# A change to a kernel

A Trainium2 kernel in raw Bass. Each change is traced through the code before it is run; then its result is given, and at the end why.

## The inputs

From the reference program:

~~~python
D_MODEL = 1024
BATCH = 1
SEQ = 2048
DEPTH = 2
DEC_BATCH = 8
DEC_SEQ = 1
PAST_LEN = 2048
PAGE_SIZE = 128
N_HEADS = 16
HEAD_DIM = 64
N_KV_HEADS = 4
Q_PER_KV = N_HEADS // N_KV_HEADS
IDX_HEADS = 8
IDX_DIM = 64
IDX_SCALE = (IDX_HEADS * IDX_DIM) ** -0.5
TOPK_MAX = 256
ROPE_THETA = 500000.0
ROPE_FRACTION = 4
Q_BLOCK = 128
ATTN_SIZES = (N_HEADS * HEAD_DIM, N_KV_HEADS * HEAD_DIM, N_KV_HEADS * HEAD_DIM,
              IDX_HEADS * IDX_DIM, IDX_DIM, IDX_HEADS)
ATTN_PROJ = sum(ATTN_SIZES)
ATTN_SPLITS = tuple(int(s) for s in np.cumsum(ATTN_SIZES)[:-1])
D_RNN = D_MODEL
RG_BLOCKS = 8
RG_BLOCK_W = D_RNN // RG_BLOCKS
CONV_W = 4
RG_C = 8.0
N_GROUPS = 4
EXPERTS_PER_GROUP = 8
N_EXPERTS = N_GROUPS * EXPERTS_PER_GROUP
TOPK_IN_GROUP = 2
D_EXPERT = 256
MOE_BLOCK = 128
N_ATTN = (DEPTH + 1) // 2
N_REC = DEPTH // 2
EPS = 1e-6
kernel_name = 'dsa_rglru_hier_moe_adaln_step'
~~~

The reference program's inputs, by name, type and shape:

~~~text
x_prompt: float32 [1, 2048, 1024]
x_sample: float32 [8, 1, 1024]
cache_k: float32 [1, 160, 128, 4, 64]
cache_v: float32 [1, 160, 128, 4, 64]
cache_kidx: float32 [1, 160, 128, 64]
state_h: float32 [1, 8, 1024]
state_conv: float32 [1, 8, 3, 1024]
page_table: int32 [8, 16]
c_prompt: float32 [1, 1024]
c_sample: float32 [8, 1024]
ada_w: float32 [2, 1024, 6144]
ada_b: float32 [2, 6144]
norm_mix_g: float32 [2, 1024]
norm_ffn_g: float32 [2, 1024]
norm_final_g: float32 [1024]
attn_w_in: float32 [1, 1024, 2120]
attn_w_out: float32 [1, 1024, 1024]
rec_w_in: float32 [1, 1024, 2048]
rec_conv_w: float32 [1, 4, 1024]
rec_conv_b: float32 [1, 1024]
rec_w_a: float32 [1, 8, 128, 128]
rec_b_a: float32 [1, 1024]
rec_w_x: float32 [1, 8, 128, 128]
rec_b_x: float32 [1, 1024]
rec_lambda: float32 [1, 1024]
rec_w_out: float32 [1, 1024, 1024]
moe_w_group: float32 [2, 1024, 4]
moe_b_group: float32 [2, 4]
moe_w_expert: float32 [2, 1024, 32]
moe_b_expert: float32 [2, 32]
moe_w1: float32 [2, 32, 1024, 512]
moe_w2: float32 [2, 32, 256, 1024]
~~~

## The kernel

This version passes the check below. Parts that the changes do not touch are left out, as marked.

~~~python
import math
from contextlib import ExitStack
import concourse.bass as bass
import numpy as np
from concourse import mybir
F32 = mybir.dt.float32
BF16 = mybir.dt.bfloat16
I32 = mybir.dt.int32
ALU = mybir.AluOpType
ACT = mybir.ActivationFunctionType
AX = mybir.AxisListType
P = 128
D = 1024
KC = D // P
SEQ = 2048
NT = SEQ // P
# ... lines 17 to 20 left out
H, DH, NKV = 16, 64, 4
GQ = H // NKV
IH, IDIM = 8, 64
IDX_SCALE = float((IH * IDIM) ** -0.5)
TOPK = 256
ROT = DH // 4
# ... lines 27 to 35 left out
NB = -(-(2 * NTOK) // BLK) + NE
NPAIR = -(-NB // 2)
MIN_BLOCKS = 2 * -(-(2 * NTOK) // (2 * BLK))
NBR = 2 * NPAIR + 2
# ... lines 40 to 45 stand in the diff
        self.whole_run, self.pool_dma = whole_run, pool_dma
    def __enter__(self):
        return self
    def __call__(self, name):
# ... lines 50 to 71 left out
def two_by_two(eng, body):
    with eng.Fori(0, NT // 2) as j:
        body(j * 2, 0, P)
        body(j * 2 + 1, 1, P)
    body(NT, 0, NS)
def with_next(eng, body):
    body(0, 0, P, P)
    body(1, 1, P, P)
    with eng.Fori(1, NT // 2 - 1) as j:
        body(j * 2, 0, P, P)
        body(j * 2 + 1, 1, P, P)
    body(NT - 2, 0, P, P)
    body(NT - 1, 1, P, NS)
    body(NT, 0, NS, 0)
def rows_of(prompt, sample, t, rows):
    return prompt[bass.ds(t * P, P)] if rows == P else sample[0:NS]
def phase_modulation(nc, T):
    with ExitStack() as ctx, Semaphores(nc, T["whole_run"]) as sems:
        def sb(name, shape, dt=F32):
            return ctx.enter_context(nc.sbuf_tensor("modulation_" + name, shape, dt))
# ... lines 92 to 99 left out
        pair = T["V1"][:, :, :, :].rearrange("p t n d -> p (t n d)").rearrange("p (u k c) -> p u k c", u=2, k=KC)
        slab = [pair[:, 0], pair[:, 1], T["KT"][:, :, :].rearrange("p n s -> p (n s)").rearrange("p (k c) -> p k c", k=KC), slab3[:, :, :]]
# ... lines 102 to 111 left out
        with nc.Block() as block:
# ... lines 113 to 125 left out
            def _(pool):
# ... lines 127 to 131 left out
                pool.affine_select(out=ident[:, :], in_=ident[:, :], compare_op=ALU.not_equal, fill=1.0,
# ... lines 133 to 186 left out
def load_modulation(eng, T, l, chunk, prompt_tile, sample_tile, sem):
    for half in range(2):
        cols = slice(half * 512, half * 512 + 512)
        eng.dma_start(prompt_tile[:, cols], T["mods"][l, chunk * 2 + half, 0:1, :].broadcast_to([P, 512])).then_inc(sem, 16)
        eng.dma_start(sample_tile[0:NS, cols], T["mods"][l, chunk * 2 + half, 1:1 + NS, :]).then_inc(sem, 16)
def phase_project(nc, T):
    with ExitStack() as ctx, Semaphores(nc, T["whole_run"], ("out_done0", "out_done1")) as sems:
        def sb(name, shape, dt=F32):
            return ctx.enter_context(nc.sbuf_tensor("project_" + name, shape, dt))
# ... lines 196 to 204 left out
        rope = sb("rope", [P, NT + 1, 2 * ROT])
# ... lines 206 to 221 left out
        with nc.Block() as block:
            @block.sync
            def _(sp):
                load_modulation(sp, T, 0, 1, gain[:, 0], gain[:, 1], mod_in)
                load_modulation(sp, T, 0, 0, shift[:, 0], shift[:, 1], mod_in)
                sp.dma_start(rope[:, 0:NT], T["rope"][0:SEQ].rearrange("(t p) r -> p t r", p=P)).then_inc(mod_in, 16)
                sp.dma_start(rope[0:NS, NT], T["rope"][SEQ:SEQ + NS]).then_inc(mod_in, 16)
# ... lines 229 to 234 left out
            def _(pool):
                pool.memset(V1[:, :, :, DH:P], 1.0).then_inc(v_copied, 1)
# ... lines 237 to 242 left out
                def store(t, b, rows):
                    pool.wait_ge(roped, t + 1)
                    if rows == P:
                        pool.tensor_copy(V1[:, bass.ds(t, 1), :, 0:DH],
                                         proj[:, b:b + 1, C_V:C_QI].rearrange("p a (n d) -> p a n d", d=DH)).then_inc(v_copied, 1)
# ... lines 248 to 261 left out
                pool.wait_ge(v_copied, 1 + NT)
                for b in range(2):
                    pool.wait_ge(out_done[b], 16 * 6 * (NT // 2 + 1 - b))
            @block.scalar
            def _(act):
# ... lines 267 to 275 left out
                def keep_keys(t):
                    act.wait_ge(k_turned, 2 + t + 1)
                    act.activation(KT[:, :, bass.ds(t * P, P)], psK[:, 0:2, :], ACT.Copy).then_inc(kT_copied, 1)
                    for half in range(2):
                        act.activation(kiT[half * DH:(half + 1) * DH, bass.ds(t * P, P)], psK[0:DH, 2, :],
# ... lines 281 to 301 left out
            def _(dve):
# ... lines 303 to 315 left out
                def body(t, b, rows, ahead):
# ... lines 317 to 319 left out
                    for c0, nh, r0 in ((0, H + NKV, 0), (C_QI, IH + 1, H + NKV)):
                        head = proj[0:rows, b, c0:c0 + nh * DH].rearrange("p (h d) -> p h d", d=DH)
# ... lines 322 to 336 left out
            def _(pe):
# ... lines 338 to 348 left out
                def turn_keys(t, b):
# ... lines 350 to 353 left out
                    pe.transpose(psK[0:DH, 2, :], proj[:, b, C_KI:C_WI], ident[:, :]).then_inc(k_turned, 1)
# ... lines 355 to 369 left out
def cum(per, t):
    return sum(per[:t])
def phase_attend(nc, T):
    with ExitStack() as ctx, Semaphores(nc, T["whole_run"], ("y_out",)) as sems:
        def sb(name, shape, dt=F32):
            return ctx.enter_context(nc.sbuf_tensor("attend_" + name, shape, dt))
# ... lines 376 to 378 left out
        KTb = sb("KTb", [P, NKV // 2, SEQ], BF16)
        w_out = sb("w_out", [P, KC, D])
        gate = sb("gate", [P, D])
        identb4 = sb("identb4", [P, GQ, P], BF16)
        causal = sb("causal", [P, P])
        q_rows = sb("q_rows", [P, D])
# ... lines 385 to 391 stand in the diff
        count = sb("count", [P, 1])
        step = sb("step", [P, 1], I32)
        cand = sb("cand", [P, 1], I32)
        balance = sb("balance", [P, 1])
        other = sb("other", [P, 1], I32)
        passed = sb("passed", [P, SEQ], BF16)
        hide = sb("hide", [P, SEQ], BF16)
# ... lines 399 to 404 stand in the diff
        oT = sb("oT", [P, KC, P])
        total = sb("total", [P, KC, P])
        x = sb("x", [P, D])
        y = sb("y", [P, D])
        big = ctx.enter_context(nc.psum_tensor("attend_big", [P, 4, 512], F32))
        aux = ctx.enter_context(nc.psum_tensor("attend_aux", [P, 2, 512], F32))
        turned = aux[:, :, :].rearrange("p a (k q) -> p (a k) q", q=P)
        po = ctx.enter_context(nc.psum_tensor("attend_po", [P, 2, 512], F32))
        (const_in, q_in, qi_in, x_in, q_turned, qT_ready, qTb_ready, qi_turned, qiT_ready, unit_filled, maxed, negmax_done,
         diag_done, dotted, relud, summed, scaled, hidden, st_filled, exped, pv_done, o_copied, o_normed,
         projected, y_copied, y_done, y_out, consts, spare) = (sem(n) for n in (
             "const_in", "q_in", "qi_in", "x_in", "q_turned", "qT_ready", "qTb_ready", "qi_turned", "qiT_ready", "unit_filled",
             "maxed", "negmax_done", "diag_done", "dotted", "relud", "summed", "scaled", "hidden", "st_filled",
# ... lines 418 to 424 stand in the diff
        I = [IH * c for c in CUTS]
        S = [NKV * (t + 1) for t in TILE]
        PIECES = 37
        def steps():
            return range(-3, NT + 1)
        def there(m):
            return 0 <= m < NT
        def slots(i):
            return S[i] // 2 if there(i) else 1
        def share_of(n, s, first, last):
            if not first <= s < last:
                return range(0)
            s, of = s - first, last - first
# ... lines 438 to 445 stand in the diff
                return range(0)
            weight = [1] if n == 1 else [2 if k < middle(i) else 1 for k in range(n - 1)] + [0]
            if n > 8:
                weight[n - 2] = 0
            done, of = sum(weight[:s]), sum(weight)
            return range(PIECES * done // of, PIECES * (done + weight[s]) // of)
        def normal_at(i, s):
            if middle(i) <= 2:
                return range(5) if s == min(1, middle(i)) else range(0)
# ... lines 455 to 460 stand in the diff
            h = 2 * j + half
            earlier = k - 1 if half else k - 2 * CUTS[m] + 1
            return h, slice(512 * c, min(512 * c + 512, L[m])), earlier
        def all_chosen(m):
            return L[m] <= TOPK
        def by_act(m):
            return L[m] >= 1024
        def asked_of(m):
            return 31 * sum(by_act(k) for k in range(m))
        def rows_of_half(half):
            return slice(half * DH, half * DH + DH)
        threshold = cand[:, 0:1].bitcast(F32)
        def rows_at(m):
            return slice(TILE[m] * P, TILE[m] * P + P)
        with nc.Block() as block:
            @block.sync
            def _(sp):
# ... lines 478 to 484 left out
                for i in steps():
                    if there(i + 3) and i + 3 > 0:
# ... lines 487 to 489 left out
                    if there(i + 2) and i + 2 > 0:
# ... lines 491 to 493 left out
                    if there(i - 1):
# ... lines 495 to 497 left out
            def _(pool):
                pool.memset(causal[:, :], 0.0).then_inc(consts, 1)
                pool.wait_ge(consts, 1)
                pool.affine_select(out=causal[:, :], in_=causal[:, :], compare_op=ALU.is_ge, fill=MASKED,
                                   base=0, pattern=[[-1, P]], channel_multiplier=1).then_inc(consts, 1)
                for n in range(GQ):
# ... lines 504 to 520 stand in the diff
                        pool.wait_ge(st_filled, sum(S[:m - 1]))
                    for half in range(2):
                        pool.drain()
                        pool.tensor_copy(half_hide[rows_of_half(half), m % 2, half, 0:L[m]], hide[rows_of_half(half), 0:L[m]]).then_inc(split_done, 1)
                def spread_maxima(m):
                    pool.wait_ge(crossed, 2 * (m + 1))
                    for half in range(2):
                        r = rows_of_half(1 - half)
                        pool.drain()
                        pool.tensor_tensor(half_bias[r, m % 2, half, :, :], identb4[r, 0:1, (1 - half) * DH:(2 - half) * DH].broadcast_to([DH, H, DH]),
                                           othermax[r, :].rearrange("p (h a) -> p h a", a=1).broadcast_to([DH, H, DH]), ALU.mult).then_inc(diag_done, 1)
                def residual(m):
# ... lines 533 to 537 left out
                    pool.wait_ge(x_in, 16 * (m + 1))
                    pool.tensor_tensor(y[:, :], y[:, :], x[:, :], ALU.add).then_inc(y_done, 1)
                    pool.wait_ge(y_done, m + 1)
                    pool.sem_inc(spare, 1)
# ... lines 542 to 551 stand in the diff
                        spread_maxima(i + 1)
                    if there(i - 1):
                        residual(i - 1)
                    if there(i + 2):
                        narrow(i + 2)
                pool.wait_ge(y_out, 16 * NT)
# ... lines 558 to 564 stand in the diff
                        act.wait_ge(st_filled, g + 1)
                        act.wait_ge(pv_done, g + 1)
                        act.activation(PT[:, g % 4, :], big[:, g % 4, :], ACT.Exp).then_inc(exped, 1)
                def copy_out(i, j):
                    for n in range(2):
                        act.wait_ge(pv_done, 4 + sum(S[:i]) + (j + 1) * S[i] // 2 - (1 - n))
                        heads = po[:, n, :].rearrange("p (h q) -> p h q", q=P)
                        at = (2 * j + n) * GQ // 2
                        for half in range(2):
                            for dst, a in ((oT, 0), (total, DH)):
                                act.activation(dst[half * DH:(half + 1) * DH, at:at + GQ // 2, :],
                                               heads[a:a + DH, half:GQ:2, :], ACT.Copy).then_inc(o_copied, 1)
                def take_projection(i):
                    for half in range(2):
# ... lines 579 to 581 left out
                        act.activation(y[:, half * 512:half * 512 + 512], aux[:, half, :], ACT.Copy).then_inc(y_copied, 1)
                def take_index_queries(m):
                    act.wait_ge(qi_turned, m + 1)
                    act.activation(qiT[:, :, :], aux[:, 0, :].rearrange("p (k q) -> p k q", q=P), ACT.Copy).then_inc(qiT_ready, 1)
                def rectify(m, pair):
                    for k in (2 * pair, 2 * pair + 1):
                        n = sum(I[:m]) + k
                        h, keys, earlier = piece(m, k)
                        act.wait_ge(dotted, n + 1)
                        act.wait_ge(summed, n + 1)
                        act.activation(relu[:, k % 4, 0:keys.stop - keys.start], aux[:, k % 2, 0:keys.stop - keys.start], ACT.Relu).then_inc(relud, 1)
                def weigh(m, r):
                    act.wait_ge(asked, asked_of(m) + r + 1)
                    act.activation(passed[:, 0:L[m]], score[:, m % 2, 0:L[m]], ACT.Sign, bias=threshold,
                                   accum_out=balance[:, :]).then_inc(balanced, 1)
                def take_queries(m):
                    act.wait_ge(q_turned, m + 1)
                    for half in range(2):
                        for r in range(2):
                            src = turned[half * DH:(half + 1) * DH].rearrange("p (j r c) q -> p r j c q", r=2, c=2)
                            dst = qT[r * DH:(r + 1) * DH, m % 3].rearrange("p (j c f) q -> p f j c q", c=2, f=2)
                            act.activation(dst[:, half], src[:, r], ACT.Copy, scale=DH ** -0.5).then_inc(qT_ready, 1)
                for i in steps():
# ... lines 605 to 611 stand in the diff
                                take_projection(i - 1)
                            if there(i):
# ... lines 614 to 637 stand in the diff
                        dve.drain()
                        if m:
                            dve.wait_ge(diag_done, 2 * m)
                        for half in range(2):
                            dve.tensor_copy(othermax[rows_of_half(1 - half), :], negmax[rows_of_half(half), :]).then_inc(crossed, 1)
                def normalise(i, part):
                    dve.wait_ge(o_copied, 16 * (i + 1))
                    if part < 4:
                        dve.reciprocal(total[:, 2 * part:2 * part + 2, :], total[:, 2 * part:2 * part + 2, :])
                    else:
                        dve.drain()
                        dve.tensor_tensor(oT[:, :, :], oT[:, :, :], total[:, :, :], ALU.mult).then_inc(o_normed, 1)
                def scale_weights(m):
                    dve.wait_ge(qi_in, 16 * (m + 1))
                    dve.tensor_scalar(wi[:, :], qi_rows[:, 512:520], IDX_SCALE, None, ALU.mult).then_inc(scaled, 1)
                    dve.drain()
                def add_up(m, pair):
                    n0 = sum(I[:m])
                    for k in (2 * pair, 2 * pair + 1):
                        h, keys, earlier = piece(m, k)
                        dst, part = score[:, m % 2, keys], relu[:, k % 4, 0:keys.stop - keys.start]
                        dve.wait_ge(relud, n0 + k + 1)
                        if h == 0:
                            dve.tensor_scalar(dst, part, wi[:, 0:1], None, ALU.mult).then_inc(summed, 1)
                        else:
                            dve.wait_ge(summed, 4 + n0 + earlier + 1)
                            dve.scalar_tensor_tensor(dst, part, wi[:, h:h + 1], dst, ALU.mult, ALU.add).then_inc(summed, 1)
                    if 2 * pair + 2 == I[m]:
                        dve.drain()
                        dve.tensor_tensor(score[:, m % 2, L[m] - P:L[m]], score[:, m % 2, L[m] - P:L[m]], causal[:, :], ALU.add)
                def counted(m, bound, op):
                    dve.drain()
                    dve.tensor_scalar(passed[:, 0:L[m]], score[:, m % 2, 0:L[m]], bound, 0.0, op, ALU.add, accum_out=count[:, :])
                    dve.drain()
                def search_with_act(m, r):
# ... lines 673 to 677 left out
                    elif r < 32:
                        bit = 31 - r
                        dve.wait_ge(balanced, asked_of(m) + r)
                        dve.tensor_scalar(step[:, :], balance[:, :], 2 * TOPK - 1.0 - L[m], float(1 << bit), ALU.is_lt, ALU.mult)
# ... lines 682 to 706 left out
                def search(m, r):
                    if r > 32:
                        finish_search(m, r - 33)
                    elif all_chosen(m):
                        return
                    elif by_act(m):
                        search_with_act(m, r)
                    elif r == 32:
                        return
                    elif r == 0:
                        counted(m, 0.0, ALU.is_ge)
                        dve.tensor_scalar(step[:, :], count[:, :], TOPK - 0.5, -1.0, ALU.is_lt, ALU.mult)
                        dve.drain()
                        dve.tensor_scalar(cand[:, :], step[:, :], 1 << 30, None, ALU.bitwise_xor)
                    else:
                        bit = 31 - r
                        counted(m, threshold, ALU.is_ge)
                        dve.tensor_scalar(step[:, :], count[:, :], TOPK - 0.5, float(1 << bit), ALU.is_lt, ALU.mult)
                        dve.drain()
                        dve.scalar_tensor_tensor(cand[:, :], step[:, :], (1 << bit) >> 1, cand[:, :],
                                                 ALU.bitwise_xor, ALU.bitwise_xor)
                def finish_search(m, part):
                    w = L[m]
                    out, at = hide[:, 0:w], score[:, m % 2, 0:w]
                    if all_chosen(m):
# ... lines 732 to 745 stand in the diff
                    elif part == 1:
                        dve.drain()
                        dve.tensor_tensor_scan(passed[:, 0:w], out, out, count[:, 0:1], ALU.add, ALU.bypass)
                    elif part == 2:
                        dve.drain()
                        dve.scalar_tensor_tensor(out, passed[:, 0:w], 0.0, out, ALU.is_gt, ALU.mult)
                    else:
                        dve.drain()
                        dve.scalar_tensor_tensor(out, at, threshold, out, ALU.is_lt, ALU.add)
                        dve.drain()
# ... lines 756 to 777 stand in the diff
                def biased(i, k):
                    n, b = place_of(i, k)
                    g = sum(S[:i]) + k
                    pe.wait_ge(exped, g + 1)
                    bank = big[:, g % 4, :].rearrange("p (a q) -> p a q", a=GQ)
                    keys = slice(b * P, (b + 1) * P)
                    for half in range(2):
                        pe.matmul(bank[:, :, half * DH:half * DH + DH], half_hide[:, i % 2, half, keys],
                                  half_bias[:, i % 2, half, n * GQ:(n + 1) * GQ, :].rearrange("p a q -> p (a q)"), start=(half == 0), stop=False)
                def scored_by_keys(i, k):
                    n, b = place_of(i, k)
                    g = sum(S[:i]) + k
                    r = slice(n % 2 * DH, n % 2 * DH + DH)
                    pe.matmul(big[:, g % 4, :], KT[r, n // 2, b * P:(b + 1) * P],
                              qT[r, i % 3, n // 2 * GQ:(n // 2 + 1) * GQ, :].rearrange("p a q -> p (a q)"),
                              start=False, stop=True).then_inc(st_filled, 1)
                def with_values(i, k):
                    n, b = place_of(i, k)
                    g = sum(S[:i]) + k
                    pe.wait_ge(exped, 4 + g + 1)
# ... lines 798 to 813 stand in the diff
                        pe.wait_ge(y_copied, 2 * i)
                    else:
                        pe.wait_ge(const_in, 16 * (KC + 2))
                    pe.wait_ge(o_normed, i + 1)
                    for half in range(2):
                        for k in range(KC):
                            last = pe.matmul(aux[:, half, :], oT[:, k, :], w_out[:, k, half * 512:half * 512 + 512],
                                             start=(k == 0), stop=(k == KC - 1))
                        last.then_inc(projected, 1)
                def aux_is_read(i):
                    pe.wait_ge(maxed, 2 + sum(U[:max(i + 2, 0)]))
                    if i > 0:
                        pe.wait_ge(y_copied, 2 * i)
                def turn_index_queries(m):
                    pe.wait_ge(qi_in, 16 * (m + 1))
                    aux_is_read(m - 3)
                    if m:
                        pe.wait_ge(relud, sum(I[:m]))
                    for k in range(IH // 2):
                        last = pe.transpose(aux[:, 0, k * P:(k + 1) * P], qi_rows[:, k * P:(k + 1) * P], ident[:, :])
                    last.then_inc(qi_turned, 1)
                def index(m, pair):
                    n0 = sum(I[:m])
                    for k in (2 * pair, 2 * pair + 1):
                        h, keys, earlier = piece(m, k)
                        r = slice(h % 2 * DH, h % 2 * DH + DH)
# ... lines 840 to 843 left out
                        pe.matmul(aux[:, k % 2, 0:keys.stop - keys.start], qiT[r, h // 2, :], kiT[r, keys], start=True, stop=True).then_inc(dotted, 1)
                def turn_queries(m):
                    pe.wait_ge(q_in, 16 * (m + 1))
                    aux_is_read(m - 2)
                    pe.wait_ge(relud, sum(I[:m + 2]))
# ... lines 849 to 851 left out
                for i in steps():
                    for s in range(slots(i)):
                        if there(i):
                            if s == 0:
                                pe.wait_ge(diag_done, 2 * (i + 1))
                                pe.wait_ge(split_done, 2 * (i + 1))
                            for k in (2 * s, 2 * s + 1):
# ... lines 859 to 865 stand in the diff
                        for pair in pairs[:early]:
                            index(i + 3, pair)
                        if s:
                            with_values(i, 2 * s - 2)
                            with_values(i, 2 * s - 1)
                        elif there(i - 1):
                            with_values(i - 1, S[i - 1] - 2)
                            with_values(i - 1, S[i - 1] - 1)
                        for u in units[len(units) // 2:]:
                            fill(i + 1, u)
                        if s == middle(i):
                            if there(i - 1):
                                project(i - 1)
                            if there(i + 3):
                                turn_index_queries(i + 3)
                        for pair in pairs[early:]:
                            index(i + 3, pair)
                    if there(i + 2):
                        turn_queries(i + 2)
def phase_sample_index(nc, T):
    with ExitStack() as ctx, Semaphores(nc, T["whole_run"], ("kis_in0", "kis_in1", "kis_in2", "kis_in3")) as sems:
        def sb(name, shape, dt=F32):
            return ctx.enter_context(nc.sbuf_tensor("index_" + name, shape, dt))
        def sem(name):
            return sems("index_" + name)
        PARTS, PAIRS, SLABS = 4, 4, 6
        GROUPS = PAGE // (2 * PAIRS)
        TP = PAGE // PARTS
# ... lines 894 to 898 left out
        parts = sb("parts", [P, PARTS], I32)
# ... lines 900 to 915 left out
        hide = sb("hide", [P, W])
# ... lines 917 to 953 left out
        keys = T["cache_kidx"].rearrange("a t d -> (a t d)").rearrange("(r x) -> r x", x=TP * IDIM)
        threshold = cand[:, 0:1].bitcast(F32)
        value_at = values[:, :].rearrange("p (b x) -> p b x", x=NPAGE * 2 * NS + 2)[:, :, 0:NPAGE * 2 * NS].rearrange("p b (j y) -> p b j y", y=2 * NS)
        with nc.Block() as block:
# ... lines 958 to 974 left out
            def _(pool):
                pool.wait_ge(parts_ready, PARTS)
                for c in range(PARTS):
                    pool.sem_inc(spare, 1)
                    pool.indirect_dma_start(out=kis[:, c * TP:(c + 1) * TP, :].rearrange("p t d -> p (t d)"), out_offset=None,
                                            in_=keys,
                                            in_offset=bass.IndirectOffsetOnAxis(ap=parts[:, c:c + 1], axis=0)).then_inc(kis_in[c], 16)
# ... lines 982 to 985 left out
                pool.affine_select(out=blk[:, :], in_=blk[:, :], compare_op=ALU.is_ge, fill=0.0,
                                   base=0, pattern=[[-NPAGE, NS]], channel_multiplier=1).then_inc(consts, 1)
                pool.affine_select(out=last_page[:, :], in_=last_page[:, :], compare_op=ALU.is_ge, fill=0.0,
                                   base=1 - NPAGE, pattern=[[-NPAGE, NS]], channel_multiplier=1).then_inc(consts, 1)
                pool.wait_ge(consts, 4)
                pool.affine_select(out=blk[:, :], in_=blk[:, :], compare_op=ALU.is_ge, fill=0.0,
                                   base=NPAGE - 1, pattern=[[NPAGE, NS]], channel_multiplier=-1).then_inc(consts, 1)
                pool.affine_select(out=last_page[:, :], in_=last_page[:, :], compare_op=ALU.is_ge, fill=0.0,
# ... lines 994 to 997 left out
                pool.affine_select(out=below[:, :, :], in_=same[:, :, :], compare_op=ALU.is_ge, fill=0.0,
# ... lines 999 to 1031 left out
            def _(dve):
                dve.memset(cond[:, :, :], 0.0)
                dve.tensor_reduce(same_row[:, :], ident[:, :].rearrange("p (g r) -> p r g", r=32)[:, 0:R, :], AX.X, ALU.add).then_inc(cond_ready, 1)
# ... lines 1035 to 1037 left out
                for c in range(PARTS):
                    dve.tensor_scalar(parts[:, c:c + 1], pages[:, :], float(PARTS), float(c), ALU.mult, ALU.add).then_inc(parts_ready, 1)
# ... lines 1040 to 1043 left out
                dve.tensor_reduce(elsewhere[:, :], last_page[:, :], AX.X, ALU.add)
# ... lines 1045 to 1049 left out
                for half in range(2):
                    dve.tensor_copy(qi2[half * DH:(half + 1) * DH, half, :], ps_misc[0:IDIM, 0:NS * IH]).then_inc(q_ready, 1)
# ... lines 1052 to 1057 left out
                dve.tensor_reduce(score[:, PAGE:W], own_weighed[:, :], AX.X, ALU.add)
# ... lines 1059 to 1061 left out
                for g in range(GROUPS):
# ... lines 1063 to 1067 left out
                    dve.tensor_reduce(score[:, g * 2 * PAIRS:(g + 1) * 2 * PAIRS], weighed[:, :, :], AX.X, ALU.add)
# ... lines 1069 to 1091 left out
                out = hide[:, 0:W]
# ... lines 1093 to 1106 left out
                dve.tensor_reduce(count[:, :], taken[:, 0:PAGE], AX.X, ALU.add).then_inc(counted_, 1)
# ... lines 1108 to 1127 left out
                pairs = listed_T[:, :, :].rearrange("p a (b y) -> p b a y", y=2)
                dve.scalar_tensor_tensor(T["pick_idx"][:, :, :], pairs[:, :, :, 1], float(PAGE), pairs[:, :, :, 0], ALU.mult, ALU.add)
            @block.tensor
            def _(pe):
# ... lines 1132 to 1190 left out
                part = modulation()
# ... lines 1192 to 1216 left out
def phase_sample_attend(nc, T):
    with ExitStack() as ctx, Semaphores(nc, T["whole_run"], ("k_in0", "k_in1", "k_in2", "k_in3", "v_in")) as sems:
        def sb(name, shape, dt=F32):
            return ctx.enter_context(nc.sbuf_tensor("sample_" + name, shape, dt))
# ... lines 1221 to 1234 left out
        hide = sb("hide", [P, W])
# ... lines 1236 to 1265 left out
        with nc.Block() as block:
            @block.sync
            def _(sp):
                for b in range(NS):
                    sp.dma_start(q_rows[b * H:(b + 1) * H, :],
                                 T["qs"][SEQ + b:SEQ + b + 1, 0:D].rearrange("a (h d) -> (a h) d", d=DH)).then_inc(q_in, 16)
# ... lines 1272 to 1282 left out
            def _(pool):
# ... lines 1284 to 1291 left out
                pool.affine_select(out=head_in[:, :, :], in_=head_in[:, :, :], compare_op=ALU.is_ge, fill=0.0,
                                   base=0, pattern=[[-H, NS], [-GQ, NKV]], channel_multiplier=1).then_inc(head_done, 1)
                pool.wait_ge(head_done, 2)
                pool.affine_select(out=head_in[:, :, :], in_=head_in[:, :, :], compare_op=ALU.is_ge, fill=0.0,
                                   base=GQ - 1, pattern=[[H, NS], [GQ, NKV]], channel_multiplier=-1).then_inc(head_done, 1)
            @block.scalar
            def _(act):
                act.wait_ge(q_turned, 3)
                for pair in range(2):
                    act.activation(KT[:, :, pair, TOPK], ps_pT[:, 3 * P + pair * NS:3 * P + (pair + 1) * NS], ACT.Copy).then_inc(kT_ready, 1)
# ... lines 1302 to 1304 left out
                act.wait_ge(maxed, 1)
# ... lines 1306 to 1308 left out
                for half in range(HALVES):
                    act.activation(own_columns(PT[:, half]), ps_pT[:, half * P:(half + 1) * P].rearrange("p (b h) -> p b h", h=H), ACT.Copy).then_inc(pT_ready, 1)
            @block.vector
            def _(dve):
                dve.memset(qm[:, :, :], 0.0).then_inc(zeroed, 1)
                dve.memset(PT[:, :, :], 0.0).then_inc(zeroed, 1)
                dve.memset(hide[:, :], 0.0).then_inc(zeroed, 1)
# ... lines 1316 to 1330 left out
                dve.tensor_reduce(negmax[:, :], s[:, :], AX.X, ALU.max, negate=True).then_inc(maxed, 1)
# ... lines 1332 to 1340 left out
                dve.tensor_reduce(o[:, :], o_all[:, :, :].rearrange("p n d -> p d n"), AX.X, ALU.add).then_inc(o_ready, 1)
                dve.wait_ge(o_turned, 1)
                for half in range(2):
                    dve.tensor_copy(oT[half * DH:(half + 1) * DH, :, :],
                                    ps_q[0:DH, 2 * P:3 * P].rearrange("p (b k a) -> p a k b", k=KC, a=2)[:, half]).then_inc(oT_ready, 1)
# ... lines 1346 to 1351 left out
            def _(pe):
                pe.wait_ge(q_in, 16 * NS)
                pe.transpose(ps_q[0:DH, 0:NS * H], q_rows[:, :], ident[:, :]).then_inc(q_turned, 1)
                pe.wait_ge(own_in, 32)
                for pair in range(2):
                    pe.transpose(ps_pT[:, 3 * P + pair * NS:3 * P + (pair + 1) * NS], k_own[:, pair * P:(pair + 1) * P], ident[0:NS, 0:NS]).then_inc(q_turned, 1)
# ... lines 1358 to 1393 left out
                pe.transpose(ps_q[0:DH, 2 * P:3 * P], o[:, :], ident[:, :]).then_inc(o_turned, 1)
# ... lines 1395 to 1401 left out
def phase_route(nc, T, l, src):
    with ExitStack() as ctx, Semaphores(nc, T["whole_run"]) as sems:
        def sb(name, shape, dt=F32):
            return ctx.enter_context(nc.sbuf_tensor(f"route{l}_" + name, shape, dt))
# ... lines 1406 to 1430 left out
        before = sb("before", [P, P], BF16)
# ... lines 1432 to 1466 left out
        with nc.Block() as block:
# ... lines 1468 to 1519 left out
            def _(act):
# ... lines 1521 to 1539 left out
                act.wait_ge(h_out[0], 16 * (NT // 2 + 1))
                act.wait_ge(h_out[1], 16 * (NT // 2))
            @block.vector
            def _(dve):
# ... lines 1544 to 1571 left out
                def wide(v, n):
# ... lines 1573 to 1586 left out
                dve.tensor_tensor(tmp[:, :, 0:NG], glog, wide(best[:, 0, :], NG), ALU.subtract).then_inc(vec, 1)
# ... lines 1588 to 1615 left out
                dve.tensor_tensor(chosen[:, :, :], tmp[:, :, :], wide(valid[:, :], NE), ALU.mult).then_inc(chosen_done, 1)
# ... lines 1617 to 1716 left out
def phase_experts(nc, T, l):
    with ExitStack() as ctx, Semaphores(nc, T["whole_run"], ("x_in0", "x_in1")) as sems:
        def sb(name, shape, dt=F32):
            return ctx.enter_context(nc.sbuf_tensor(f"experts{l}_" + name, shape, dt))
# ... lines 1721 to 1878 left out
def phase_combine(nc, T, l, src, dst, final):
    DEEP = 4
    with ExitStack() as ctx, Semaphores(nc, T["whole_run"], tuple(f"y_in{b}" for b in range(DEEP))) as sems:
        def sb(name, shape, dt=F32):
            return ctx.enter_context(nc.sbuf_tensor(f"combine{l}_" + name, shape, dt))
# ... lines 1884 to 1891 left out
        junk = sb("junk", [P, D])
# ... lines 1893 to 1904 left out
        with nc.Block() as block:
# ... lines 1906 to 1950 left out
            def _(act):
                def weigh(t, b, rows):
                    act.wait_ge(y_in[b], 32 * turn(t))
                    act.activation(y[0:rows, b, 0, :], y[0:rows, b, 0, :], ACT.Copy, scale=share[0:rows, t:t + 1, 0]).then_inc(weighed, 1)
# ... lines 1955 to 1988 left out
def phase_recurrent(nc, T, src, dst):
    with ExitStack() as ctx, Semaphores(nc, T["whole_run"]) as sems:
        def sb(name, shape, dt=F32):
            return ctx.enter_context(nc.sbuf_tensor("recurrent_" + name, shape, dt))
# ... lines 1993 to 2053 left out
        with nc.Block() as block:
            @block.sync
            def _(sy):
                def modulation(chunk, tile_, row, rows, s):
                    for half in range(2):
                        part = T["mods"][1, chunk * 2 + half, row:row + rows, :]
                        sy.dma_start(tile_[0:(P if rows == 1 else rows), half * 512:half * 512 + 512],
                                     part.broadcast_to([P, 512]) if rows == 1 else part).then_inc(s, 16)
# ... lines 2062 to 2167 left out
            def _(dve):
# ... lines 2169 to 2221 left out
                def body(q, W, rows, ahead):
                    def weigh(c):
                        n = q * KC + c
                        dve.wait_ge(a_done, 2 + n + 1)
                        dve.scalar_tensor_tensor(thi[:, c % 2, 0:W], thi[:, c % 2, 0:W], 1.0, xc[:, c % 2, 0:W], ALU.add, ALU.mult)
                        dve.drain()
                        dve.scalar_tensor_tensor(v[:, c, 0:W], a[:, c, 0:W], 1.0, thi[:, c % 2, 0:W], ALU.add, ALU.mult).then_inc(v_done, 1)
# ... lines 2229 to 2455 left out
~~~

## The check

Each version is built for the chip and then run in the instruction-level simulator with its race detector on. The run must end, and the outputs must be finite and agree with the reference within bounds. A version can fail by a data race, a semaphore race, a deadlock, NaN or inf, wrong values, a read of memory that it has not written, or a refusal by the build. The simulator fills memory that was never written with NaN and refuses most reads of bytes that still belong to an earlier tile.

## Change 1, to the kernel above

~~~diff
--- before.py
+++ after.py
@@ -40,6 +40,7 @@
 PLAN_START, PLAN_LAST, PLAN_END = NB, NB + NE, NB + NE + 1
 MASKED = -1.0e30
 BIG = 1.0e30
+LOWEST = -3.0e38
 class Semaphores:
     def __init__(self, nc, whole_run, pool_dma=()):
         self.nc, self.ctx, self.all = nc, ExitStack(), []
@@ -385,7 +386,7 @@
         qi_rows = sb("qi_rows", [P, 520])
         wi = sb("wi", [P, IH])
         qT = sb("qT", [P, 3, H // 2, P])
-        qTb = sb("qTb", [P, H, P], BF16)
+        qTb = sb("qTb", [P, H // 2, P], BF16)
         qiT = sb("qiT", [P, IH // 2, P])
         score = sb("score", [P, 2, SEQ])
         relu = sb("relu", [P, 4, 512])
@@ -399,6 +400,7 @@
         half_hide = sb("half_hide", [P, 2, 2, SEQ], BF16)
         half_bias = sb("half_bias", [P, 2, 2, H, DH], BF16)
         othermax = sb("othermax", [P, H])
+        junk = sb("junk", [P, 2, 512], BF16)
         mx = sb("mx", [P, H, 4])
         negmax = sb("negmax", [P, H])
         PT = sb("PT", [P, 4, 512])
@@ -418,7 +420,8 @@
              "exped", "pv_done", "o_copied", "o_normed", "projected", "y_copied", "y_done",
              "y_out", "consts", "spare"))
         crossed, split_done, asked, balanced = (sem(n) for n in ("crossed", "split_done", "asked", "balanced"))
-        TILE = [0] + list(range(1, NT, 2)) + list(range(NT - 2, 0, -2))
+        RAMP = [1, 4, 8, 12]
+        TILE = RAMP + [t for t in range(NT - 1, -1, -1) if t not in RAMP]
         L = [P * (t + 1) for t in TILE]
         CUTS = [-(-l // 512) for l in L]
         U = [H * c for c in CUTS]
@@ -438,8 +441,11 @@
             return range(n * s // of, n * (s + 1) // of)
         def middle(i):
             return slots(i) // 2
-        def units_at(i, s):
-            return share_of(U[i + 1], s, 0, max(middle(i), 1)) if there(i + 1) else range(0)
+        def unit_pairs_at(i, s):
+            return share_of(U[i + 1] // 2, s, 0, max(middle(i), 1)) if there(i + 1) else range(0)
+        def unit_pair(m, v):
+            jg, c = divmod(v, CUTS[m])
+            return jg // GQ, jg % GQ, c, slice(512 * c, min(512 * c + 512, L[m]))
         def pieces_at(i, s):
             n = slots(i)
             if not there(i + 2):
@@ -455,6 +461,12 @@
             return share_of(5, s, 1, middle(i))
         def pairs_at(i, s):
             return share_of(I[i + 3] // 2, s, middle(i), slots(i)) if there(i + 3) else range(0)
+        def parts_at(i, s):
+            return max(len(unit_pairs_at(i, s)), len(pairs_at(i, s)), 1)
+        def rounds_at(i, s, n, of):
+            rounds = pieces_at(i, s)
+            rounds = range(rounds.start, max(min(rounds.stop, 33), rounds.start))
+            return rounds[len(rounds) * n // of:len(rounds) * (n + 1) // of]
         def piece(m, k):
             j, rest = divmod(k, 2 * CUTS[m])
             c, half = divmod(rest, 2)
@@ -504,17 +516,16 @@
                     pool.tensor_copy(identb4[:, n, :], ident[:, :]).then_inc(consts, 1)
                 for n in range(NKV // 2):
                     pool.tensor_copy(KTb[:, n, :], KT[:, n, :]).then_inc(consts, 1)
-                pool.memset(qTb[:, :, :], 0.0).then_inc(consts, 1)
                 for half in range(2):
                     pool.drain()
                     pool.memset(half_hide[rows_of_half(1 - half), :, half, :], 1.0).then_inc(consts, 1)
-                pool.wait_ge(consts, 7 + GQ)
+                pool.wait_ge(consts, 6 + GQ)
                 for half in range(2):
                     for b in range(2):
                         pool.drain()
                         pool.tensor_copy(half_bias[rows_of_half(half), b, half, :, :],
                                          identb4[rows_of_half(half), 0:1, half * DH:half * DH + DH].broadcast_to([DH, H, DH])).then_inc(consts, 1)
-                pool.wait_ge(consts, 11 + GQ)
+                pool.wait_ge(consts, 10 + GQ)
                 def split_hide(m):
                     pool.wait_ge(hidden, m + 1)
                     if m > 1:
@@ -542,10 +553,7 @@
                     pool.dma_start(T["xa"][rows_at(m), :], y[:, :]).then_inc(y_out, 16)
                 def narrow(m):
                     pool.wait_ge(qT_ready, 4 * (m + 1))
-                    for r in range(2):
-                        pool.drain()
-                        pool.tensor_copy(qTb[r * DH:(r + 1) * DH, :, :].rearrange("p (j r g) q -> p r j (g q)", r=2, g=GQ)[:, r],
-                                         qT[r * DH:(r + 1) * DH, m % 3].rearrange("p (j g) q -> p j (g q)", g=GQ)).then_inc(qTb_ready, 1)
+                    pool.tensor_copy(qTb[:, :, :], qT[:, m % 3]).then_inc(qTb_ready, 1)
                 for i in steps():
                     if there(i + 1):
                         split_hide(i + 1)
@@ -558,7 +566,7 @@
             @block.scalar
             def _(act):
                 act.sem_inc(exped, 4)
-                act.wait_ge(consts, 11 + GQ)
+                act.wait_ge(consts, 10 + GQ)
                 def exponentials(i, s):
                     for k in (2 * s, 2 * s + 1):
                         g = sum(S[:i]) + k
@@ -605,7 +613,7 @@
                     for s in range(slots(i)):
                         if there(i):
                             exponentials(i, s)
-                        if s == 0 and there(i - 1):
+                        if s == 0 and there(i - 1) and middle(i) == 0:
                             copy_out(i - 1, 1)
                         if s == middle(i):
                             if there(i - 1):
@@ -614,24 +622,33 @@
                                 copy_out(i, 0)
                             if there(i + 3):
                                 take_index_queries(i + 3)
-                        for pair in pairs_at(i, s):
-                            rectify(i + 3, pair)
-                        if there(i + 2) and by_act(i + 2):
-                            for r in pieces_at(i, s):
-                                if r < 31:
-                                    weigh(i + 2, r)
+                        pairs, parts = pairs_at(i, s), parts_at(i, s)
+                        for n in range(parts):
+                            if n < len(pairs):
+                                rectify(i + 3, pairs[n])
+                            if there(i + 2) and by_act(i + 2):
+                                for r in rounds_at(i, s, n, parts):
+                                    if r < 31:
+                                        weigh(i + 2, r)
+                        if s == 0 and there(i - 1) and middle(i) > 0:
+                            copy_out(i - 1, 1)
                     if there(i + 2):
                         take_queries(i + 2)
             @block.vector
             def _(dve):
                 dve.sem_inc(maxed, 2)
                 dve.sem_inc(summed, 4)
-                dve.wait_ge(consts, 11 + GQ)
+                dve.wait_ge(consts, 10 + GQ)
                 def largest(m, u):
-                    h, c = divmod(u, CUTS[m])
-                    wide = min(512, L[m] - 512 * c)
+                    j, g, c, keys = unit_pair(m, u // 2)
+                    h = (2 * j + u % 2) * GQ + g
+                    wide = keys.stop - keys.start
+                    if u == 0:
+                        dve.wait_ge(hidden, m + 1)
                     dve.wait_ge(unit_filled, sum(U[:m]) + u + 1)
-                    dve.tensor_reduce(mx[:, h, c:c + 1], aux[:, u % 2, 0:wide], AX.X, ALU.max).then_inc(maxed, 1)
+                    dve.wait_ge(maxed, sum(U[:m]) + u + 1)
+                    dve.tensor_tensor_reduce(junk[:, u % 2, 0:wide], aux[:, u % 2, 0:wide], hide[:, keys], 1.0, LOWEST,
+                                             ALU.add, ALU.max, mx[:, h, c:c + 1]).then_inc(maxed, 1)
                     if u == U[m] - 1:
                         dve.drain()
                         dve.tensor_reduce(negmax[:, :], mx[:, :, 0:CUTS[m]], AX.X, ALU.max, negate=True).then_inc(negmax_done, 1)
@@ -732,14 +749,13 @@
                         if part == 3:
                             if m:
                                 dve.wait_ge(split_done, 2 * m)
-                                dve.wait_ge(unit_filled, sum(U[:m]))
+                            dve.drain()
                             dve.memset(out, 0.0)
                             dve.drain()
                             dve.tensor_tensor(hide[:, w - P:w], hide[:, w - P:w], causal[:, :], ALU.add).then_inc(hidden, 1)
                     elif part == 0:
                         if m:
                             dve.wait_ge(split_done, 2 * m)
-                            dve.wait_ge(unit_filled, sum(U[:m]))
                         counted(m, threshold, ALU.is_gt)
                         dve.tensor_scalar(out, at, threshold, None, ALU.is_equal)
                         dve.tensor_scalar(count[:, :], count[:, :], -float(TOPK), None, ALU.add)
@@ -756,22 +772,28 @@
                         dve.tensor_scalar(out, out, -BIG, None, ALU.mult).then_inc(hidden, 1)
                 for i in steps():
                     for s in range(slots(i)):
-                        for u in units_at(i, s):
-                            largest(i + 1, u)
-                        if there(i - 1):
-                            for part in normal_at(i, s):
-                                normalise(i - 1, part)
-                        if s == middle(i) and there(i + 3):
-                            scale_weights(i + 3)
-                        for pair in pairs_at(i, s):
-                            add_up(i + 3, pair)
-                        if there(i + 2):
-                            for r in pieces_at(i, s):
+                        units, pairs = unit_pairs_at(i, s), pairs_at(i, s)
+                        parts = parts_at(i, s)
+                        for n in range(parts):
+                            for r in rounds_at(i, s, n, parts):
+                                search(i + 2, r)
+                            if n < len(units):
+                                largest(i + 1, 2 * units[n])
+                                largest(i + 1, 2 * units[n] + 1)
+                            if n == 0 and there(i - 1):
+                                for part in normal_at(i, s):
+                                    normalise(i - 1, part)
+                            if n == 0 and s == middle(i) and there(i + 3):
+                                scale_weights(i + 3)
+                            if n < len(pairs):
+                                add_up(i + 3, pairs[n])
+                        for r in pieces_at(i, s):
+                            if r > 32:
                                 search(i + 2, r)
             @block.tensor
             def _(pe):
                 pe.sem_inc(pv_done, 4)
-                pe.wait_ge(consts, 11 + GQ)
+                pe.wait_ge(consts, 10 + GQ)
                 def place_of(i, k):
                     j, rest = divmod(k, S[i] // 2)
                     return 2 * j + rest % 2, rest // 2
@@ -798,16 +820,15 @@
                     if b == 0 and i + n // 2 > 0:
                         pe.wait_ge(o_copied, 8 * (2 * i + n // 2))
                     pe.matmul(po[:, n % 2, :], V1[:, b, n, :], PT[:, g % 4, :], start=(b == 0), stop=(b == S[i] // NKV - 1)).then_inc(pv_done, 1)
-                def fill(m, u):
-                    h, c = divmod(u, CUTS[m])
-                    n = min(512, L[m] - 512 * c)
-                    keys = slice(512 * c, 512 * c + n)
-                    if u == 0:
-                        pe.wait_ge(qTb_ready, 2 * (m + 1))
-                        pe.wait_ge(hidden, m + 1)
-                    pe.wait_ge(maxed, sum(U[:m]) + u + 1)
-                    pe.matmul(aux[:, u % 2, 0:n], identb4[:, 0, :], hide[:, keys], start=True, stop=False)
-                    pe.matmul(aux[:, u % 2, 0:n], qTb[:, h, :], KTb[:, h // GQ // 2, keys], start=False, stop=True).then_inc(unit_filled, 1)
+                def fill(m, v):
+                    j, g, c, keys = unit_pair(m, v)
+                    if v == 0:
+                        pe.wait_ge(qTb_ready, m + 1)
+                    for half in range(2):
+                        r = rows_of_half(half)
+                        pe.wait_ge(maxed, sum(U[:m]) + 2 * v + half + 1)
+                        pe.matmul(aux[:, half, 0:keys.stop - keys.start], qTb[r, j * GQ + g, :], KTb[r, j, keys],
+                                  start=True, stop=True).then_inc(unit_filled, 1)
                 def project(i):
                     pe.wait_ge(maxed, 2 + sum(U[:i + 3]))
                     if i:
@@ -859,7 +880,7 @@
                                 biased(i, k)
                             for k in (2 * s, 2 * s + 1):
                                 scored_by_keys(i, k)
-                        units, pairs = units_at(i, s), pairs_at(i, s)
+                        units, pairs = unit_pairs_at(i, s), pairs_at(i, s)
                         early = 0 if s == middle(i) else (len(pairs) + 1) // 2
                         for u in units[:len(units) // 2]:
                             fill(i + 1, u)
~~~

### Trace

1. Hunks in order.
 - `LOWEST = -3.0e38` is added.
 - `qTb` shrinks to `[P, H // 2, P]` BF16. `junk` `[P, 2, 512]` BF16 is added.
 - `TILE` becomes `RAMP + ...`, which moves `L`, `CUTS`, `U`, `I`, `S`.
 - `units_at` becomes `unit_pairs_at`/`unit_pair`. `parts_at` and `rounds_at` are new.
 - Pool: the `qTb` memset goes, `consts` totals drop by 1, and `narrow` becomes one copy.
 - ACT: `consts` 10+GQ, `copy_out(i - 1, 1)` moved, `rectify` and `weigh` interleaved.
 - DVE: `largest` adds `hide` to PSUM `aux` itself. `finish_search` loses two `unit_filled` waits and gains a drain. Search, maxima, normalise and add-up are interleaved by part.
 - PE: `fill` is per pair into both `aux` banks, without the hide matmul.

2. Sizes. `TILE` = 1,4,8,12,15,14,13,11,10,9,7,6,5,3,2,0. `CUTS` = 1,2,3,4,4,4,4,3,3,3,2,2,2,1,1,1. `U[0]`=16, `I[0]`=8, `I[1]`=16, `I[2]`=24. `slots` = 4,10,18,26,32,... down to 8,6,2. Steps outside the tiles have one slot and `middle` 0. SBUF: `qTb` loses 2048 bytes per partition and `junk` adds 2048, so the total does not grow.

3. Do the `consts` totals agree? One memset fewer gives 6+GQ, and four half_bias copies give 10+GQ. All waiters that the diff shows changed alike, so this closes. `qTb_ready` is now one per tile, and `fill` waits `m + 1`. The copy covers all 128 partitions and 8 groups, so every byte read by `qTb[r, j * GQ + g, :]` (j up to 1, g up to 3, index up to 7) is written first.

4. Is `aux` protected in `fill`? `maxed` starts at 2. Bank `half` for u=2v+half waits `sum(U[:m]) + 2 * v + half + 1`, which means u-2 has been reduced. `unit_filled` rises once per half and `largest` waits for its own u. The row halves come from partitions 0-63 and 64-127 and write different banks. The Trainium skill's PSUM page makes two row tiles in one bank × quadrant a collision; here the banks differ and reuse of a bank waits for its reader.

5. New operand check: `tensor_tensor_reduce` takes one PSUM fp32 input and one SBUF BF16 input. The Trainium skill's PSUM page allows at most one tensor input from PSUM on VectorE, so this is within it. `junk` reuse waits on `maxed` for u-2. The `mx` columns are read after `dve.drain()`.

6. Can `hide` be overwritten before `largest(i+1)` reads it, now that the `unit_filled` waits are gone? In step 0 (4 slots) the weights are 2,2,1,0, giving pieces 0-13, 14-28, 29-36. Units fall in slots 0 and 1; `r > 32` falls in slot 2. In a one-slot step, `r > 32` runs after the part loop. `counted` or the new `dve.drain()` comes first. The suspicion closes.

7. Moved `copy_out(i-1, 1)`: at slot 0 it now follows the weighs. In slot 1 of i=15, PE's `with_values(15, 0)` waits `o_copied` 8*30 = 240, and copies for tiles 0..14 give 15*16 = 240, issued at the end of slot 0. For i=16, `middle` is 0 and the early placement applies. Both are satisfied.

8. Does the interleave on DVE agree with PE's order? In a middle trip, i=4 (32 slots, middle 16), unit pairs lie in slots 0-15 and index pairs in 16-31. No slot holds both, so DVE never waits for an index piece while PE waits on an unread unit.

9. The one-slot steps differ. At i=-1: `there(0)`, so `unit_pairs_at(-1, 0)` = `share_of(8, 0, 0, 1)` = 0..7. `there(2)`, so `pairs_at(-1, 0)` = `share_of(12, 0, 0, 1)` = 0..11. Both sit in slot 0, and `parts` = 12.

 DVE part 0: some rounds of `search(1, r)` (L=640, below 1024, so ACT is not needed), then `largest(0, 0)`, `largest(0, 1)`, `scale_weights(2)`, then `add_up(2, 0)`. The last executes `dve.wait_ge(relud, n0 + k + 1)` with n0 = 8+16 = 24, so it needs 25.

10. Who raises `relud` to 25? Only `rectify(2, 0)` on ACT, after `act.wait_ge(dotted, n + 1)`, that is 25. `dotted` 25 comes from PE's `index(2, 0)`.

 PE in that slot: `early = 0 if s == middle(i)`, and s = middle = 0, so `pairs[:0]` is empty. PE therefore runs `fill(0, 0..3)`, then `fill(0, 4..7)`, then `turn_index_queries(2)`, and only then `index(2, 0)`.

11. How far do the fills get? v=0 waits 1 and 2: `maxed` starts at 2, so it passes. v=1 waits 3 and 4: DVE's u=0 and u=1 raise `maxed` to 4, so it passes. v=2, half 0, waits 0 + 4 + 0 + 1 = 5, which needs `largest(0, 2)`. DVE issues that in part 1, after `add_up(2, 0)`.

 Can anything else raise `maxed`? Only `dve.sem_inc(maxed, 2)` and `largest` do. Can an earlier piece raise `relud`? Tiles 0 and 1 contribute 24 exactly. `turn_index_queries(2)` itself waits, through `aux_is_read(-1)`, for `maxed` 2+16 = 18, so even that transpose cannot precede the maxima.

12. The cycle is closed: DVE at `relud` 25, ACT at `dotted` 25, PE at `maxed` 5. It rests on program order on each queue, which waits cannot overtake. Before the change DVE ran all of `units_at` before any `add_up`, so the same slot drained. The left-out lines of `index` can only add waits, which does not break the cycle.

13. Remaining place: later slots with pairs only. `rectify` of pair n needs `add_up` of pair n-2, whose preceding search rounds need only weighs of earlier parts. That holds.

14. Weighing: the data accesses checked close. The fault in steps 9-12 occurs on every schedule, in step i=-1, before any tile is attended, and no value is written wrongly before it. The forecast is that the three engines stop for ever, with `maxed` at 4 and `relud` and `dotted` at 24.

Verdict before the run: it deadlocks (chance of passing: 3 in 100).

### Result

The version deadlocked.

~~~text
DeadlockException: Deadlock detected!
simulate(): machine quiescent with 31 timeline(s) still parked — deadlock:
  core 0 I-11544: parked on SemWait { wait: SyncWait { sync_type: semaphore, id: 144, ant_name: Some("attend_maxed"), wait_mode: sem_ge_imm, wait_value: Some(5), wait_reg: None }, receive_overhead_ns: 29 }
  core 0 I-1595: parked on SemWait { wait: SyncWait { sync_type: semaphore, id: 141, ant_name: Some("attend_qi_turned"), wait_mode: sem_ge_imm, wait_value: Some(3), wait_reg: None }, receive_overhead_ns: 0 }
  core 0 I-1741: parked on SemWait { wait: SyncWait { sync_type: semaphore, id: 163, ant_name: Some("attend_crossed"), wait_mode: sem_ge_imm, wait_value: Some(2), wait_reg: None }, receive_overhead_ns: 8 }
  core 0 I-2155: parked on SemWait { wait: SyncWait { sync_type: semaphore, id: 141, ant_name: Some("attend_qi_turned"), wait_mode: sem_ge_imm, wait_value: Some(3), wait_reg: None }, receive_overhead_ns: 8 }
  core 0 I-2157: p
~~~

## Trying a fix

Steps 9-12 found this: `attend_maxed` 5 is PE's `fill(0, 2)`. `attend_qi_turned` 3 fits ACT's `take_index_queries(2)`, one wait before `dotted`; `attend_crossed` 2 is Pool's `spread_maxima(0)`. The message is cut at I-2157. All maxima must precede `add_up` where `middle(i)` is 0.

~~~diff
--- before.py
+++ after.py
@@ -778,7 +778,7 @@
                             for r in rounds_at(i, s, n, parts):
                                 search(i + 2, r)
-                            if n < len(units):
-                                largest(i + 1, 2 * units[n])
-                                largest(i + 1, 2 * units[n] + 1)
+                            for v in (units[n:n + 1] if middle(i) else units if n == 0 else ()):
+                                largest(i + 1, 2 * v)
+                                largest(i + 1, 2 * v + 1)
                             if n == 0 and there(i - 1):
                                 for part in normal_at(i, s):
~~~

At i = -1 all 16 maxima now come in part 0, so `maxed` reaches 18 and PE goes on to `turn_index_queries(2)` and `index(2, 0)`. The rounds before them belong to tile 1, whose L of 640 needs no ACT. Other steps keep their interleave, and none mixes units with pairs in a slot. No count or buffer changes. The risk is a race or value fault in the new `tensor_tensor_reduce` that the deadlock hid; a pass is likelier. Chance of passing: 85 in 100.

The patched version passed the check.

The run confirms that the cycle at i = -1 is gone, and that the new maxima and the moved `copy_out` give no race or wrong value in the simulator; the patched version was not run on a chip. The patch cures the fault. It gives up only the interleave of tile 0's maxima with tile 1's search rounds in that one step, and no printed line shows another place to mend.

## Why change 1 failed

The deciding rule is the code's: each engine runs its queue in order, so a wait never lets a later call on the same queue go first. Before the change, DVE's order of all units and then the pairs was the same as PE's, and that alone protected this slot. The Trainium skill's page on debugging hangs names unsatisfiable semaphore waits as a cause of hangs, so a chip would hang too (not run).

The trace in hindsight. The forecast was right, and steps 9 to 11 decided it.

Step 12 is false in "ACT at `dotted` 25": at `s == middle(i)` ACT first runs `take_index_queries(2)`, which waits for `qi_turned` 3. The cycle is therefore DVE, ACT, PE with ACT one call earlier; step 10 describes the later wait in `rectify` correctly. The final counts in step 14, `maxed` 4 and `relud` and `dotted` 24, agree with the code. The failing run stopped at i = -1 and left steps 6 and 7 untested. The patched version ran through every step and passed, which agrees with steps 4 to 8 and 13.

To carry over. When one engine's loop is changed to interleave two kinds of work that another engine still issues one kind after the other, trace every step where both kinds share a slot, the short prologue steps included, and follow each queue's first unmet wait.
